# A change to a kernel

A Trainium2 kernel in Tile. Each change is traced through the code before it is run; then its result is given, and at the end why.

## The inputs

From the reference program:

~~~python
D_MODEL = 1024
BATCH = 1
SEQ = 512
DEPTH = 2
MEM_LEN = 256
EPS = 1e-6
NEG_INF = -1e30
FORCE_SCORE = 1e4
CONV_CH = 512
CONV_WIDTH = 31
NSA_HEADS = 8
NSA_KV_GROUPS = 2
NSA_HEAD_DIM = 64
CMP_BLOCK = 32
CMP_STRIDE = 16
CMP_HIDDEN = 256
SLC_BLOCK = 64
N_SELECT = 16
WINDOW = 512
NSA_QBLOCK = 64
MLA_HEADS = 4
Q_RANK = 384
KV_RANK = 256
QK_NOPE = 128
QK_ROPE = 64
V_DIM = 128
ROPE_THETA = 10000.0
ATTN_QBLOCK = 128
REL_BUCKETS = 32
REL_MAX_DIST = 128
XATTN_HEADS = 4
XATTN_HEAD_DIM = 128
FFN_HIDDEN = -(-8 * D_MODEL // (3 * 256)) * 256
IN_SIZES = (2 * CONV_CH, NSA_HEADS * NSA_HEAD_DIM, 6 * NSA_KV_GROUPS * NSA_HEAD_DIM, 3 * NSA_HEADS, Q_RANK, KV_RANK, QK_ROPE, 3 * D_MODEL)
IN_COLS = 2 * CONV_CH + NSA_HEADS * NSA_HEAD_DIM + 6 * NSA_KV_GROUPS * NSA_HEAD_DIM + 3 * NSA_HEADS + Q_RANK + KV_RANK + QK_ROPE + 3 * D_MODEL
kernel_name = 'hybrid_conformer_nsa_mla_block'
~~~

The reference program's inputs, by name, type and shape:

~~~text
x: float32 [1, 512, 1024]
mem: float32 [1, 256, 1024]
positions: int32 [1, 512]
rel_bias: float32 [32, 8]
norm_mix: float32 [2, 1024]
norm_xattn: float32 [2, 1024]
norm_mem: float32 [2, 1024]
norm_ffn: float32 [2, 1024]
norm_final: float32 [1024]
w_in: float32 [2, 1024, 6104]
conv_w: float32 [2, 31, 512]
conv_b: float32 [2, 512]
conv_ln_g: float32 [2, 512]
conv_ln_b: float32 [2, 512]
w_branch_conv: float32 [2, 512, 1024]
cmp_pos_k: float32 [2, 32, 64]
cmp_w1_k: float32 [2, 2048, 256]
cmp_b1_k: float32 [2, 256]
cmp_w2_k: float32 [2, 256, 64]
cmp_pos_v: float32 [2, 32, 64]
cmp_w1_v: float32 [2, 2048, 256]
cmp_b1_v: float32 [2, 256]
cmp_w2_v: float32 [2, 256, 64]
w_branch_nsa: float32 [2, 512, 1024]
mla_norm_q: float32 [2, 384]
mla_norm_kv: float32 [2, 256]
w_uq: float32 [2, 384, 768]
w_ukv: float32 [2, 256, 1024]
w_branch_mla: float32 [2, 512, 1024]
w_out: float32 [2, 1024, 1024]
w_xq: float32 [2, 1024, 512]
w_xkv: float32 [2, 1024, 1024]
w_xo: float32 [2, 512, 1024]
w_gate_up: float32 [2, 1024, 5632]
w_down: float32 [2, 2816, 1024]
~~~

## The kernel

This version passes the check below. Parts that the changes do not touch are left out, as marked.

~~~python
import math
from contextlib import ExitStack
import concourse.bass as bass
import concourse.tile as tile
from concourse import mybir
from concourse._compat import with_exitstack
F32 = mybir.dt.float32
F32R = mybir.dt.float32r
I32 = mybir.dt.int32
AF = mybir.ActivationFunctionType
OP = mybir.AluOpType
PSUM = bass.MemoryType.PSUM
DRAM = bass.MemoryType.DRAM
L = 2
T = 512
D = 1024
NT = T // 128
KD = D // 128
MEM = 256
EPS = 1e-6
NEG = -1e30
CH = 512
TAPS = 31
HEADS = 8
NCMP = 31
FFN = 2816
NBIAS = 640
Z_A, Z_B, Z_Q = 0, 512, 1024
Z_KC, Z_VC, Z_KS, Z_VS, Z_KW, Z_VW = 1536, 1664, 1792, 1920, 2048, 2176
Z_G, Z_CQ, Z_CKV, Z_KR = 2304, 2328, 2712, 2968
Z_M = 3032
def pieces(value, bits, n):
    out = []
    for _ in range(n - 1):
        e = math.frexp(value)[1]
        step = 2.0 ** (e - bits)
        part = math.floor(value / step) * step
        out.append(part)
        value -= part
    return out + [value]
@with_exitstack
def kernel_body(ctx, tc, x, mem, positions, rel_bias, norm_mix, norm_xattn, norm_mem, norm_ffn, norm_final,
# ... lines 43 to 45 left out
                      w_xq, w_xkv, w_xo, w_gate_up, w_down,
                      c_ident, c_flip, c_onehot, c_freq, out, dbg=None):
    nc = tc.nc
    cst = ctx.enter_context(tc.tile_pool(name="cst", bufs=1))
    sb = ctx.enter_context(tc.tile_pool(name="sb", bufs=1))
    ps = ctx.enter_context(tc.tile_pool(name="ps", bufs=1, space=PSUM))
    dr = ctx.enter_context(tc.tile_pool(name="dr", bufs=1, space=DRAM))
    BUFS = {"op": 32, "P": 6, "PTh": 2, "PTl": 2, "raw": 2, "wh": 3, "wl": 3, "o8": 2, "u": 2, "ca": 4, "BT": 1,
            "st": 16, "gB": 1, "vec": 1, "b1": 1, "h1": 2, "kc": 1, "vc": 1, "g24": 1}
    PBUFS = {"mm": 3, "pv": 1, "s": 2, "t": 2}
    def new(tag, shape=(128, 512), dt=F32, name=None):
        return sb.tile(list(shape), dt, name=name or tag, tag=tag, bufs=BUFS[tag])
    def bank(tag, name=None):
        return ps.tile([128, 512], F32, name=name or f"ps_{tag}", tag=tag, bufs=PBUFS[tag])
    def f(ap):
        return ap.bitcast(F32)
    def mm3(o, lh, ll, rh, rl, start, stop):
        nc.tensor.matmul(o, lh, rh, start=start, stop=False)
        nc.tensor.matmul(o, lh, rl, start=False, stop=False)
        nc.tensor.matmul(o, ll, rh, start=False, stop=stop)
    def hilo(hi, lo, src, scale=None):
        if scale is None:
            nc.scalar.copy(hi, src)
            nc.vector.tensor_tensor(lo, src, f(hi), op=OP.subtract)
        else:
            nc.scalar.activation(hi, src, AF.Copy, scale=scale)
            nc.vector.scalar_tensor_tensor(lo, src, scale, f(hi), op0=OP.mult, op1=OP.subtract)
    def load(parts):
        raw = new("raw", (128, 2048))
        for view, src in parts(raw):
            nc.sync.dma_start(view, src)
        return raw
    def unit(src, shape):
        n = math.prod(shape)
        h = new("wh", (128, 1024), F32R)
        l = new("wl", (128, 1024), F32R)
        names = " ".join("abc"[:len(shape)])
        kw = dict(zip("abc", shape))
        hv = h[:, :n].rearrange(f"p ({names}) -> p {names}", **kw) if len(shape) > 1 else h[:, :n]
        lv = l[:, :n].rearrange(f"p ({names}) -> p {names}", **kw) if len(shape) > 1 else l[:, :n]
        hilo(hv, lv, src)
        return hv, lv
    def fm_blocks(w, cols, kt):
        per = 2048 // (kt * 128)
        for i in range(0, len(cols), per):
            c = cols[i:i + per]
            n = len(c)
            def parts(raw):
                rv = raw[:, :kt * n * 128].rearrange("p (k c) -> p k c", k=kt)
                j = 0
                while j < n:
                    e = j + 1
                    while e < n and c[e] == c[e - 1] + 128:
                        e += 1
                    yield (rv[:, :, j * 128:e * 128],
                           w[:, c[j]:c[j] + (e - j) * 128].rearrange("(k p) c -> p k c", p=128))
                    j = e
            raw = load(parts)
            rv = raw[:, :kt * n * 128].rearrange("p (k c) -> p k c", k=kt)
            for j in range(n):
                yield unit(rv[:, :, j * 128:(j + 1) * 128], (kt, 128))
    def fm_gemm(o, wu, xs, kt, cols=((0, 512),)):
        wh, wl = wu
        for c0, c1 in cols:
            for k in range(kt):
                xh, xl = xs(k)
                mm3(o[:, c0:c1], wh[:, k, :], wl[:, k, :], xh[:, c0:c1], xl[:, c0:c1], k == 0, k == kt - 1)
    ident = cst.tile([128, 128], F32, name="ident")
    nc.scalar.dma_start(ident, c_ident)
    mhalf = cst.tile([128, 4], F32, name="mhalf")
    nc.vector.memset(mhalf, -0.5)
    zero1 = cst.tile([128, 1], F32, name="zero1")
    nc.vector.memset(zero1, 0.0)
    xd = dr.tile([T, D], F32, name="xd")
    bd = dr.tile([2, 128, 4, 512], F32, name="bd")
    vd = dr.tile([HEADS, NBIAS], F32, name="vd")
    hTh = cst.tile([128, KD, T], F32R, name="hTh")
    hTl = cst.tile([128, KD, T], F32R, name="hTl")
    def hx(k):
        return hTh[:, k, :], hTl[:, k, :]
    def rows_bcast(src, n):
        return bass.AP(tensor=src.tensor, offset=src.offset, ap=[[0, 128], [1, n]])
    def load_gain(vec):
        g = new("gB", (128, D))
        nc.scalar.dma_start(g, rows_bcast(vec, D))
        return g
    def rstd_of(ss, n):
        r = new("st", (128, 8), name="rs")
        if n == 2:
            nc.vector.scalar_tensor_tensor(r[:, 0:1], ss[:, 0:1], EPS, ss[:, 1:2], op0=OP.add, op1=OP.add)
        else:
            nc.vector.tensor_scalar(r[:, 0:1], ss[:, 0:1], EPS, None, op0=OP.add)
        nc.gpsimd.tensor_tensor(r[:, 1:2], r[:, 0:1], mhalf[:, 0:1], op=OP.pow)
        return r[:, 1:2]
    def norm_rows(halves, g):
        ss = new("st", (128, 8), name="ss")
# ... lines 142 to 149 left out
        return hn
    def turn(src, n):
        tp = bank("t")
        for c in range(n):
            nc.tensor.transpose(tp[:, c * 128:(c + 1) * 128], src[:, c * 128:(c + 1) * 128], ident)
        return tp
    def norm_to_hT(halves, g, t):
        for i, h in enumerate(norm_rows(halves, g)):
            tp = turn(h, 4).rearrange("p (k c) -> p k c", k=4)
            hilo(hTh[:, 4 * i:4 * i + 4, t * 128:(t + 1) * 128], hTl[:, 4 * i:4 * i + 4, t * 128:(t + 1) * 128], tp)
    def show(name, ap, view=None):
        if dbg is not None and name in dbg:
            dst = dbg[name] if view is None else view(dbg[name])
            nc.gpsimd.dma_start(dst, ap)
    cosT = cst.tile([128, NT, 32], F32, name="cosT")
    sinT = cst.tile([128, NT, 32], F32, name="sinT")
    nsinT = cst.tile([128, NT, 32], F32, name="nsinT")
    def rotary_tables():
        pi = cst.tile([128, NT], I32, name="pos_i")
        nc.scalar.dma_start(pi, positions.rearrange("o (t p) -> p (o t)", p=128))
        fq = cst.tile([128, 32], F32, name="freq")
        nc.scalar.dma_start(fq, c_freq)
        pf = cst.tile([128, NT], F32, name="pos_f")
        nc.vector.tensor_copy(pf, pi)
        a = new("P", name="ang")[:, 0:128].rearrange("p (t d) -> p t d", t=NT)
        k = new("P", name="turns")[:, 0:128].rearrange("p (t d) -> p t d", t=NT)
        for t in range(NT):
            nc.vector.tensor_scalar(a[:, t, :], fq, pf[:, t:t + 1], None, op0=OP.mult)
        magic = 1.5 * 2.0 ** 23
        for e in (17, 6, 0):
            period = 2.0 * math.pi * 2.0 ** e
            nc.vector.tensor_scalar(k, a, 1.0 / period, magic, op0=OP.mult, op1=OP.add)
            nc.vector.tensor_scalar(k, k, magic, None, op0=OP.subtract)
            for c in pieces(period, 11, 4):
                nc.vector.scalar_tensor_tensor(a, k, -c, a, op0=OP.mult, op1=OP.add)
        lim = 3.1415925
        nc.vector.tensor_scalar(a, a, lim, -lim, op0=OP.min, op1=OP.max)
        nc.scalar.activation(sinT, a, AF.Sin)
        nc.vector.tensor_scalar(nsinT, sinT, -1.0, None, op0=OP.mult)
        nc.vector.tensor_scalar(a, a, math.pi / 2, None, op0=OP.add)
        nc.vector.tensor_scalar(k, a, math.pi, -2.0 * math.pi, op0=OP.is_gt, op1=OP.mult)
        nc.vector.tensor_tensor(a, a, k, op=OP.add)
        nc.vector.tensor_scalar(a, a, lim, -lim, op0=OP.min, op1=OP.max)
        nc.scalar.activation(cosT, a, AF.Sin)
    def bias_tables():
        rb = new("st", (128, 8), name="rb")[0:33]
        nc.vector.memset(rb, NEG)
        nc.scalar.dma_start(rb[0:32], rel_bias)
        oh = new("gB", (128, D), name="oh")[0:33, 0:NBIAS]
        nc.scalar.dma_start(oh, c_onehot)
        flip = new("vec", (128, 256), name="flip")[:, 0:128]
        nc.scalar.dma_start(flip, c_flip)
        for c0, c1 in ((0, 512), (512, NBIAS)):
            v = bank("mm")
            nc.tensor.matmul(v[0:HEADS, 0:c1 - c0], rb, oh[:, c0:c1], start=True, stop=True)
            s = new("P", name="vs")
            nc.vector.tensor_copy(s[0:HEADS, 0:c1 - c0], v[0:HEADS, 0:c1 - c0])
            nc.scalar.dma_start(vd[:, c0:c1], s[0:HEADS, 0:c1 - c0])
        for h in range(HEADS):
            r = new("P", name="br")
            nc.sync.dma_start(r, bass.AP(tensor=vd.tensor, offset=vd.offset + h * NBIAS, ap=[[1, 128], [1, 512]]))
            b = bank("mm")
            nc.tensor.matmul(b, flip, r, start=True, stop=True)
            s = new("P", name="bs")
            nc.vector.tensor_copy(s, b)
            nc.scalar.dma_start(bd[h // 4, :, h % 4, :], s)
    seen = cst.tile([128, 1], F32, name="seen")
    nc.gpsimd.memset(seen, 1.0)
    nc.gpsimd.affine_select(out=seen, in_=seen, pattern=[[0, 1]], compare_op=OP.is_ge, fill=0.0, base=-31,
                            channel_multiplier=1)
    def tm_accs(tags):
        return [bank(tag) for tag in tags]
    def tm_gemm(accs, units, ks, kt, tail):
        units = list(units) if tail is None else units
        held = []
        i = 0
        def run(group, t):
            for k, wh, wl in group:
                xh, xl = ks(k)
                xh, xl = xh[:, t * 128:(t + 1) * 128], xl[:, t * 128:(t + 1) * 128]
                o = accs[t][:, 0:wh.shape[-1]]
                nc.tensor.matmul(o, xh, wh, start=k == 0, stop=False)
                nc.tensor.matmul(o, xh, wl, start=False, stop=False)
                nc.tensor.matmul(o, xl, wh, start=False, stop=k == kt - 1)
        total = None
        for group in units:
            held.append(group)
            if len(held) > tail:
                g = held.pop(0)
                for t in range(NT):
                    run(g, t)
        for t in range(NT):
            for g in held:
                run(g, t)
            yield t
    def stack_q(dst, src, odd, scale):
        a, b = (slice(64, 128), slice(0, 64)) if odd else (slice(0, 64), slice(64, 128))
        nc.scalar.activation(dst[a], src[a], AF.Copy, scale=scale)
        nc.vector.scalar_tensor_tensor(dst[b], src[a], scale, f(dst[a]), op0=OP.mult, op1=OP.subtract)
    def stack_k(da, db, src, second):
        r = slice(64, 128) if second else slice(0, 64)
        o = slice(0, 64) if second else slice(64, 128)
        nc.scalar.copy(da[r], src[r])
        nc.scalar.copy(da[o], src[r])
        nc.vector.tensor_tensor(db[r], src[r], f(da[r]), op=OP.subtract)
        nc.vector.tensor_tensor(db[o], src[r], f(da[r]), op=OP.subtract)
    def mix(l, x_src, g_mix, x_now):
        W = w_in[l]
        v1 = new("vec", (128, 256), name="v1")
        for m in range(4):
            nc.scalar.dma_start(v1[m * TAPS:(m + 1) * TAPS, 0:128], conv_w[l, :, m * 128:(m + 1) * 128])
        for i, vec in enumerate((conv_b, conv_ln_g, conv_ln_b)):
            nc.scalar.dma_start(v1[i * 4:i * 4 + 4, 128:256], vec[l].rearrange("(m p) -> m p", p=128))
        for i, vec in enumerate((cmp_pos_k, cmp_pos_v)):
            nc.scalar.dma_start(v1[12 + 16 * i:28 + 16 * i, 128:256], vec[l].rearrange("(k q) d -> k (q d)", q=2))
        gL = new("gB", (128, D), name="gL")
        nc.scalar.dma_start(gL[:, 0:384], rows_bcast(mla_norm_q[l], 384))
        nc.scalar.dma_start(gL[:, 384:640], rows_bcast(mla_norm_kv[l], 256))
        for t in range(NT):
            norm_to_hT(x_now(t), g_mix, t)
        show(f"hT{l}", f(hTh))
        if l == 0:
            rotary_tables()
        tv = bank("t")
        nc.tensor.transpose(tv[:, 0:124], v1[0:124, 0:128], ident[0:124, 0:124])
        nc.tensor.transpose(tv[:, 124:168], v1[0:44, 128:256], ident[0:44, 0:44])
        vT = cst.tile([128, 168], F32, name=f"vT{l}")
        nc.vector.tensor_scalar(vT[:, 0:124], tv[:, 0:124], 0.5, None, op0=OP.mult)
        nc.vector.tensor_copy(vT[:, 124:168], tv[:, 124:168])
        cw = vT[:, 0:124].rearrange("p (m j) -> p m j", m=4)
        cb, lg, lb = vT[:, 124:128], vT[:, 128:132], vT[:, 132:136]
        pos2 = [vT[:, 136:152], vT[:, 152:168]]
        g24 = new("g24", (128, NT, 24))
        cqT = [(new("op", dt=F32R), new("op", dt=F32R)) for _ in range(3)]
        krot = new("P", name="krot")
        def x_units(n, cols):
            w = sum(c1 - c0 for c0, c1 in cols)
            for k0 in range(0, KD, 4):
                def parts(raw):
                    rv = raw[:, :4 * w].rearrange("p (k c) -> p k c", k=4)
                    j = 0
                    for c0, c1 in cols:
                        yield (rv[:, :, j:j + c1 - c0],
                               W[k0 * 128:(k0 + 4) * 128, c0:c1].rearrange("(k p) c -> p k c", p=128))
                        j += c1 - c0
                rv = load(parts)[:, :4 * w].rearrange("p (k c) -> p k c", k=4)
                for k in range(0, 4, 2):
                    h, lo = unit(rv[:, k:k + 2, :], (2, w))
                    yield [(k0 + k + i, h[:, i, :], lo[:, i, :]) for i in range(2)]
        def latent(src, n, g, dst, t):
            ss = new("st", (128, 8), name="ss")
            cn = new("P", name="cn")
            nc.scalar.activation(cn[:, 0:n], src, AF.Square, scale=n ** -0.5, accum_out=ss[:, 0:1])
            r = rstd_of(ss, 1)
            nc.vector.scalar_tensor_tensor(cn[:, 0:n], src, r, g, op0=OP.mult, op1=OP.mult)
            tp = turn(cn, n // 128)
            for k in range(n // 128):
                s = slice(t * 128, (t + 1) * 128)
                hilo(dst[k][0][:, s], dst[k][1][:, s], tp[:, k * 128:(k + 1) * 128])
        def rope(dst, src, n, t):
            s4 = src.rearrange("p h (q d) -> p h q d", q=2)
            d4 = dst.rearrange("p h (q d) -> p h q d", q=2)
            tmp = new("P", name="rt")
            nc.vector.tensor_tensor(tmp[:, 0:n * 64].rearrange("p (h d) -> p h d", d=32),
                                    src.rearrange("p h (q d) -> p (h q) d", q=2),
                                    cosT[:, t, None, :].to_broadcast([128, 2 * n, 32]), op=OP.mult)
            nc.vector.tensor_tensor(d4[:, :, 0, :], s4[:, :, 1, :],
                                    nsinT[:, t, None, :].to_broadcast([128, n, 32]), op=OP.mult)
            nc.vector.tensor_tensor(d4[:, :, 1, :], s4[:, :, 0, :],
                                    sinT[:, t, None, :].to_broadcast([128, n, 32]), op=OP.mult)
            nc.vector.tensor_tensor(dst, dst, tmp[:, 0:n * 64].rearrange("p (h d) -> p h d", h=n), op=OP.add)
        accs = tm_accs(("mm", "mm", "mm", "pv"))
        for t in tm_gemm(accs, x_units(472, ((Z_G, Z_CKV), (Z_KR, Z_M))), hx, KD, 2):
            a = accs[t]
            nc.scalar.activation(g24[:, t, :], a[:, 0:24], AF.Tanh, scale=0.5)
            nc.vector.tensor_scalar(g24[:, t, :], g24[:, t, :], 1.0, 0.5, op0=OP.add, op1=OP.mult)
            rope(krot[:, t * 64:(t + 1) * 64].rearrange("p (h d) -> p h d", h=1),
                 a[:, 408:472].rearrange("p (h d) -> p h d", h=1), 1, t)
            latent(a[:, 24:408], 384, gL[:, 0:384], cqT, t)
        kpe = (new("op", dt=F32R), new("op", dt=F32R))
        tp = bank("t")
        for t in range(NT):
            nc.tensor.transpose(tp[0:64, t * 128:(t + 1) * 128], krot[:, t * 64:(t + 1) * 64], ident)
        stack_k(kpe[0], kpe[1], tp, False)
        ckvT = [(new("op", dt=F32R), new("op", dt=F32R)) for _ in range(2)]
        V = [[new("op", dt=F32R) for g in range(2)] for b in range(2)]
        Vv = [[V[b][g].rearrange("p (j c) -> p j c", j=4) for g in range(2)] for b in range(2)]
        accs = tm_accs(("mm", "mm", "mm", "pv"))
        for t in tm_gemm(accs, x_units(512, ((Z_VS, Z_KW), (Z_VW, Z_G), (Z_CKV, Z_KR))), hx, KD, 2):
            a = accs[t]
            for b in range(2):
                for g in range(2):
                    o = b * 128 + g * 64
                    hilo(Vv[b][g][:, t, 0:64], Vv[b][g][:, t, 64:128], a[:, o:o + 64])
            latent(a[:, 256:512], 256, gL[:, 384:640], ckvT, t)
        X = []
        K2 = [[None, None], [None, None]]
        Q2 = [None] * HEADS
        cols = [Z_KC, Z_VC, Z_KS, Z_KW] + [Z_Q + 128 * i for i in range(4)]
        for i, wu in enumerate(fm_blocks(W, cols, KD)):
            p = bank("mm")
            fm_gemm(p, wu, hx, KD)
            if i < 2:
                xt = new("o8", (128, 2, 16, 64), F32R, name="xt")
                for g in range(2):
                    xf = new("P", name="xf")
                    xv = xf[:, 0:496].rearrange("p (k c) -> p k c", k=16)
                    r = slice(g * 64, g * 64 + 64)
                    for q in range(2):
                        o = slice(q * 64, q * 64 + 64)
                        base = p[r]
                        view = bass.AP(tensor=base.tensor, offset=base.offset + q,
# ... lines 362 to 375 left out
        kc = new("kc", (128, 2, 2, 32), F32R)
        nc.vector.memset(f(kc), 0.0)
        vc = new("vc", (32, 2, 128), F32R)
        nc.vector.memset(f(vc), 0.0)
        def w2_parts(w, reps):
            def parts(raw):
                rv = raw[:, :reps * 128].rearrange("p (k r c) -> p k r c", k=2, r=reps)
                for r in range(reps):
                    yield rv[:, :, r, :], w.rearrange("(k p) c -> p k c", p=128)
            return parts
        for i, (w1, xt) in enumerate(((cmp_w1_k[l], X[0]), (cmp_w1_v[l], X[1]))):
            p = bank("mm")
            n = 2 * NCMP
            for k0 in range(0, 16, 8):
                raw = load(lambda raw: [(raw.rearrange("p (k c) -> p k c", k=8),
                                         w1[k0 * 128:(k0 + 8) * 128, :].rearrange("(k p) c -> p k c", p=128))])
                rv = raw.rearrange("p (k c) -> p k c", k=8)
                for k1 in range(0, 8, 4):
                    wh, wl = unit(rv[:, k1:k1 + 4, :], (4, 256))
                    for k2 in range(4):
                        k = k0 + k1 + k2
                        mm3(p[0:n, 0:256], xt[:, 0, k, 0:n], xt[:, 1, k, 0:n], wh[:, k2, :], wl[:, k2, :],
                            k == 0, k == 15)
            b1 = new("b1", (64, 256))
            vec = (cmp_b1_k, cmp_b1_v)[i]
            nc.scalar.dma_start(b1, bass.AP(tensor=vec.tensor, offset=vec[l].offset, ap=[[0, 64], [1, 256]]))
            h1 = new("h1", (64, 256))
            u = new("h1", (64, 256), name="gu")
            nc.vector.tensor_tensor(h1[0:n], p[0:n, 0:256], b1[0:n], op=OP.add)
            nc.vector.tensor_tensor(u[0:n], h1[0:n], h1[0:n], op=OP.mult)
            nc.vector.tensor_scalar(u[0:n], u[0:n], 0.044715, 1.0, op0=OP.mult, op1=OP.add)
            nc.vector.tensor_tensor(u[0:n], u[0:n], h1[0:n], op=OP.mult)
            nc.scalar.activation(u[0:n], u[0:n], AF.Tanh, scale=math.sqrt(2.0 / math.pi))
            nc.vector.scalar_tensor_tensor(h1[0:n], u[0:n], 1.0, h1[0:n], op0=OP.add, op1=OP.mult)
            tp = bank("t")
            for k in range(2):
                nc.tensor.transpose(tp[:, k * 64:k * 64 + n], h1[0:n, k * 128:(k + 1) * 128], ident[0:n, 0:n])
            hT = new("h1", (128, 2, 2, 64), F32R, name="h1T")
            tv = tp[:, 0:128].rearrange("p (k c) -> p k c", k=2)[:, :, 0:n]
            hilo(hT[:, 0, :, 0:n], hT[:, 1, :, 0:n], tv, 0.5)
            if i == 0:
                raw2 = load(w2_parts(cmp_w2_k[l], 2))
                w2k = unit(raw2[:, 0:256].rearrange("p (k c) -> p k c", k=2), (2, 128))
                o = bank("mm")
                for k in range(2):
                    mm3(o[:, 0:n], w2k[0][:, k, :], w2k[1][:, k, :], hT[:, 0, k, 0:n], hT[:, 1, k, 0:n],
                        k == 0, k == 1)
                ov = o[:, 0:n].rearrange("p (g c) -> p g c", g=2)
                hilo(kc[:, 0, :, 0:NCMP], kc[:, 1, :, 0:NCMP], ov)
            else:
                raw2 = load(w2_parts(cmp_w2_v[l], 1))
                w2v = unit(raw2[:, 0:128].rearrange("p (k c) -> p k c", k=2), (2, 64))
                o = bank("mm")
                for g in range(2):
                    c = slice(g * NCMP, (g + 1) * NCMP)
                    for k in range(2):
                        mm3(o[0:NCMP, g * 64:(g + 1) * 64], hT[:, 0, k, c], hT[:, 1, k, c], w2v[0][:, k, :],
                            w2v[1][:, k, :], k == 0, k == 1)
                ov = o[0:NCMP, 0:128].rearrange("p (g c) -> p g c", g=2)
                hilo(vc[0:NCMP, :, 0:64], vc[0:NCMP, :, 64:128], ov)
        if l == 0:
            bias_tables()
        o_nsa = new("o8", (128, 4, T), name="o_nsa")
        for g in range(2):
            BT = new("BT", (128, 4, 512))
            nc.sync.dma_start(BT, bd[g])
            for i in range(NT):
                n = (i + 1) * 128
                q = slice(i * 128, (i + 1) * 128)
                pv = bank("pv")
                gates = g24[:, i, g * 12:(g + 1) * 12].rearrange("p (h b) -> p h b", b=3)
                first = True
                nb = 8 * (i + 1) - 1
                S = bank("s")
# ... lines 450 to 453 left out
                A = new("P", name="Pc")
# ... lines 455 to 478 left out
                for b in range(2):
# ... lines 480 to 482 left out
                    P = []
                    for h in range(4):
                        S = bank("s")
# ... lines 486 to 515 left out
        for m in range(4):
# ... lines 517 to 526 left out
            us.append(u)
            c = new("ca", name="ca")
            us[m] = (u, c)
            tc.cur_priority += 100000
            nc.vector.tensor_scalar(c, u[:, 0:T], cw[:, m, 0:1], cb[:, m:m + 1], op0=OP.mult, op1=OP.add)
            for j in range(1, TAPS):
                nc.vector.scalar_tensor_tensor(c, u[:, j:j + T], cw[:, m, j:j + 1], c, op0=OP.mult, op1=OP.add)
            tc.cur_priority -= 100000
        kn = [None] * 4
        Vm = [None] * NT
        raw = load(lambda raw: [(raw.rearrange("p (k c) -> p k c", k=2),
                                 w_ukv[l].rearrange("(k p) c -> p k c", p=128))])
        rv = raw.rearrange("p (k h c) -> p k h c", k=2, h=4)
        wkh = new("wh", (128, 1024), F32R), new("wl", (128, 1024), F32R)
        wvh = new("wh", (128, 1024), F32R), new("wl", (128, 1024), F32R)
        for k in range(2):
            for w, c0 in ((wkh, 0), (wvh, 128)):
                hilo(w[0][:, k * 512:(k + 1) * 512].rearrange("p (h c) -> p h c", h=4),
                     w[1][:, k * 512:(k + 1) * 512].rearrange("p (h c) -> p h c", h=4), rv[:, k, :, c0:c0 + 128])
        for h in range(4):
            p = bank("mm")
            for k in range(2):
                c = slice(k * 512 + h * 128, k * 512 + (h + 1) * 128)
                mm3(p, wkh[0][:, c], wkh[1][:, c], ckvT[k][0], ckvT[k][1], k == 0, k == 1)
            kn[h] = (new("op", dt=F32R), new("op", dt=F32R))
            hilo(kn[h][0], kn[h][1], p)
        for t in range(NT):
            p = bank("mm")
            s = slice(t * 128, (t + 1) * 128)
            for k in range(2):
                c = slice(k * 512, (k + 1) * 512)
                mm3(p, ckvT[k][0][:, s], ckvT[k][1][:, s], wvh[0][:, c], wvh[1][:, c], k == 0, k == 1)
            Vm[t] = (new("op", dt=F32R), new("op", dt=F32R))
            hilo(Vm[t][0], Vm[t][1], p)
        wq = w_uq[l].rearrange("(k p) (h c) -> p k h c", p=128, h=4)
        raw = load(lambda raw: [(raw[:, k * 256:(k + 1) * 256].rearrange("p (h c) -> p h c", h=4),
                                 wq[:, k, :, 128:192]) for k in range(3)])
        wp = unit(raw[:, 0:768].rearrange("p (k c) -> p k c", k=3), (3, 256))
        qrot = []
        for t in range(NT):
            p = bank("mm")
            s = slice(t * 128, (t + 1) * 128)
            for k in range(3):
                mm3(p[:, 0:256], cqT[k][0][:, s], cqT[k][1][:, s], wp[0][:, k, :], wp[1][:, k, :], k == 0, k == 2)
            qr = new("P", name="qr")
            rope(qr[:, 0:256].rearrange("p (h d) -> p h d", h=4), p[:, 0:256].rearrange("p (h d) -> p h d", h=4), 4, t)
            qrot.append(qr)
        qpe = [None] * 4
        for m in range(2):
            tp = bank("t")
            for t in range(NT):
                nc.tensor.transpose(tp[:, t * 128:(t + 1) * 128], qrot[t][:, m * 128:(m + 1) * 128], ident)
            for o in range(2):
                qpe[2 * m + o] = new("op", dt=F32R)
                stack_q(qpe[2 * m + o], tp, o == 1, 1.0)
        qn = [None] * 4
        for h0 in range(0, 4, 2):
# ... lines 584 to 586 left out
            for h in range(h0, h0 + 2):
                p = bank("mm")
                c = slice((h - h0) * 128, (h - h0 + 1) * 128)
                for k in range(3):
                    mm3(p, wn[0][:, k, c], wn[1][:, k, c], cqT[k][0], cqT[k][1], k == 0, k == 2)
                qn[h] = (new("op", dt=F32R), new("op", dt=F32R))
                hilo(qn[h][0], qn[h][1], p)
        sc = (128 + 64) ** -0.5
        o_mla = new("o8", (128, 4, T), name="o_mla")
        mask = new("BT", (128, 4, 512), name="mask")[:, 0, :]
        nc.gpsimd.memset(mask, 0.0)
        nc.gpsimd.affine_select(out=mask, in_=mask, pattern=[[-1, 512]], compare_op=OP.is_ge, fill=NEG, base=384,
                                channel_multiplier=1)
        for h in range(4):
            P = []
            for i in range(NT):
                n = (i + 1) * 128
                q = slice(i * 128, (i + 1) * 128)
                S = bank("s")
                o = S[:, 0:n]
                nc.tensor.matmul(o, qn[h][0][:, q], kn[h][0][:, 0:n], start=True, stop=False)
                nc.tensor.matmul(o, qn[h][0][:, q], kn[h][1][:, 0:n], start=False, stop=False)
                nc.tensor.matmul(o, qn[h][1][:, q], kn[h][0][:, 0:n], start=False, stop=False)
                nc.tensor.matmul(o, qpe[h][:, q], kpe[0][:, 0:n], start=False, stop=False)
                nc.tensor.matmul(o, qpe[h][:, q], kpe[1][:, 0:n], start=False, stop=True)
                p = new("P")
                s = new("st", (128, 8), name="s1")
                nc.vector.tensor_tensor_reduce(out=p[:, 0:n], in0=o, in1=mask[:, 512 - n:512], scale=-sc,
                                               scalar=-NEG, op0=OP.add, op1=OP.min, accum_out=s[:, 0:1])
                nc.scalar.activation(p[:, 0:n], p[:, 0:n], AF.Exp, bias=s[:, 0:1], scale=-1.0, accum_out=s[:, 1:2])
                nc.vector.reciprocal(s[:, 2:3], s[:, 1:2])
                nc.scalar.activation(p[:, 0:n], p[:, 0:n], AF.Copy, scale=s[:, 2:3])
                P.append(p)
            pv = bank("pv")
            for j in range(NT):
                tp = bank("t")
# ... lines 623 to 631 left out
        def split4(src):
            r = []
            for k in range(4):
                r.append((new("op", dt=F32R), new("op", dt=F32R)))
                hilo(r[k][0], r[k][1], src[:, k, :])
            return r
        def gates_of(b):
            for wu in fm_blocks(W, [Z_M + b * D + 128 * m for m in range(KD)], KD):
                p = bank("mm")
                fm_gemm(p, wu, hx, KD)
                yield p
# ... lines 643 to 665 left out
        cn = []
# ... lines 667 to 714 left out
    def row_units(w, kt):
        for k0 in range(0, kt, 2):
            raw = load(lambda raw: [(raw.rearrange("p (k c) -> p k c", k=2),
                                     w[k0 * 128:(k0 + 2) * 128, :].rearrange("(k p) c -> p k c", p=128))])
            for k in range(2):
                h, lo = unit(raw[:, k * 1024:(k + 1) * 1024], (1024,))
                yield k0 + k, h, lo
    def residual(acts, kt, w, xs, after, tail=2):
        tags = ("t", "t", "s", "s", "mm", "mm", "mm", "pv")
        accs = [bank(tag) for tag in tags]
        held = []
        def run(group, t):
            for c in range(2):
                for k, wh, wl in group:
                    xh, xl = acts(k)
                    s = slice(t * 128, (t + 1) * 128)
                    o = accs[2 * t + c]
                    r = slice(c * 512, (c + 1) * 512)
                    nc.tensor.matmul(o, xh[:, s], wh[:, r], start=k == 0, stop=False)
                    nc.tensor.matmul(o, xh[:, s], wl[:, r], start=False, stop=False)
                    nc.tensor.matmul(o, xl[:, s], wh[:, r], start=False, stop=k == kt - 1)
# ... lines 736 to 746 left out
    def load_x(src):
        xs = []
        for t in range(NT):
            hs = []
            for c in range(2):
                h = new("op", name="x")
                nc.sync.dma_start(h, src[t * 128:(t + 1) * 128, c * 512:(c + 1) * 512])
                hs.append(h)
            xs.append(hs)
        return xs
# ... lines 757 to 760 left out
    for l in range(L):
# ... lines 762 to 776 left out
        def mx(k):
            return [w[:, (k % 2) * 256:(k % 2 + 1) * 256] for w in mT[k // 2]]
# ... lines 779 to 782 left out
        for h, wu in enumerate(fm_blocks(w_xkv[l], [128 * h for h in range(4)], KD)):
# ... lines 784 to 806 left out
        for wu in fm_blocks(w_xq[l], [128 * h for h in range(4)], KD):
# ... lines 808 to 812 left out
        sc = 128 ** -0.5
        ox = []
        for m in range(2):
            P = []
            for i in range(NT):
                q = slice(i * 128, (i + 1) * 128)
                S = bank("s")
# ... lines 820 to 837 left out
            for o in range(2):
# ... lines 839 to 849 left out
                ox.append((new("op", dt=F32R, name="ox"), new("op", dt=F32R, name="ox")))
                hilo(ox[h][0], ox[h][1], pv)
        residual(lambda k: ox[k], 4, w_xo[l], xs, lambda t: norm_to_hT(xs[t], g_f, t))
        show(f"xx{l}_0", xs[0][0])
        last = l == L - 1
        g_next = load_gain(norm_final if last else norm_mix[l + 1])
        act = []
        homes = ["op"] * 12 + ["o8"] * 4 + ["BT"] * 2 + ["ca"] * 2 + ["PT"] * 2
        shared = {}
        def act_slots(m):
            home = homes[m]
            if home == "PT":
                return new("PTh", dt=F32R, name="ah"), new("PTl", dt=F32R, name="al")
            if home in ("o8", "BT"):
                i = shared.setdefault(home, [None, 0])
                r = []
                for _ in range(2):
                    if i[0] is None:
                        i[0], i[1] = new(home, (128, 4, 512), F32R, name="a4"), 0
                    r.append(i[0][:, i[1], :])
                    i[1] += 1
                    if i[1] == 4:
                        i[0] = None
                return r
            return new(home, dt=F32R, name="ah"), new(home, dt=F32R, name="al")
        cols = []
# ... lines 876 to 878 left out
        for i, wu in enumerate(fm_blocks(w_gate_up[l], cols, KD)):
# ... lines 880 to 893 left out
            def after(t):
                for c in range(2):
                    nc.scalar.dma_start(xd[t * 128:(t + 1) * 128, c * 512:(c + 1) * 512], xs[t][c])
        else:
            def after(t):
                for c, h in enumerate(norm_rows(xs[t], g_next)):
                    nc.sync.dma_start(out[0, t * 128:(t + 1) * 128, c * 512:(c + 1) * 512], h)
# ... lines 901 to 903 left out
_INS = ['x', 'mem', 'positions', 'rel_bias', 'norm_mix', 'norm_xattn', 'norm_mem', 'norm_ffn', 'norm_final',
# ... lines 905 to 908 left out
_OUTS = [((1, T, D), 'float32')]
# ... lines 910 to 928 left out
def kernel(**inputs):
# ... lines 930 to 937 left out
    for name, a in given.items():
        a = _np.ascontiguousarray(a)
        arrays[f"in_{name}_dram"] = a
        args.append(nc.dram_tensor(f"in_{name}_dram", a.shape, _mybir.dt.from_np(a.dtype), kind="ExternalInput").ap())
    for i, (shape, dtype) in enumerate(_OUTS):
        dt = _mybir.dt.from_np(_np.dtype(dtype))
        args.append(nc.dram_tensor(f"out_{i}_dram", shape, dt, kind="ExternalOutput").ap())
# ... lines 945 to 949 left out
~~~

## The check

Each version is built for the chip and then run in the instruction-level simulator with its race detector on. The run must end, and the outputs must be finite and agree with the reference within bounds. A version can fail by a data race, a semaphore race, a deadlock, NaN or inf, wrong values, a read of memory that it has not written, or a refusal by the build. The simulator fills memory that was never written with NaN and refuses most reads of bytes that still belong to an earlier tile. Tile gives a tile its slot at its first write; tiles of one tag take their slots in the order in which the code first writes them, while other ready work may be reordered; a deadlock over slots is found when the kernel is built.

## Change 1, to the kernel above

~~~diff
--- before.py
+++ after.py
@@ -50,8 +50,8 @@
     sb = ctx.enter_context(tc.tile_pool(name="sb", bufs=1))
     ps = ctx.enter_context(tc.tile_pool(name="ps", bufs=1, space=PSUM))
     dr = ctx.enter_context(tc.tile_pool(name="dr", bufs=1, space=DRAM))
-    BUFS = {"op": 32, "P": 6, "PTh": 2, "PTl": 2, "raw": 2, "wh": 3, "wl": 3, "o8": 2, "u": 2, "ca": 4, "BT": 1,
-            "st": 16, "gB": 1, "vec": 1, "b1": 1, "h1": 2, "kc": 1, "vc": 1, "g24": 1}
+    BUFS = {"op": 28, "P": 6, "PTh": 2, "PTl": 2, "raw": 2, "wh": 3, "wl": 3, "o8": 2, "u": 2, "ca": 4, "BT": 1,
+            "st": 16, "gB": 1, "vec": 1, "b1": 1, "h1": 2, "kc": 1, "vc": 1, "g24": 1, "w2": 1, "rt": 1, "sq": 3, "rst": 1}
     PBUFS = {"mm": 3, "pv": 1, "s": 2, "t": 2}
     def new(tag, shape=(128, 512), dt=F32, name=None):
         return sb.tile(list(shape), dt, name=name or tag, tag=tag, bufs=BUFS[tag])
@@ -85,6 +85,12 @@
         lv = l[:, :n].rearrange(f"p ({names}) -> p {names}", **kw) if len(shape) > 1 else l[:, :n]
         hilo(hv, lv, src)
         return hv, lv
+    def unit2(src, shape):
+        n = math.prod(shape)
+        w = new("w2", (128, 2, 256), F32R)
+        v = [w[:, i, :n].rearrange("p (a b) -> p a b", a=shape[0]) for i in range(2)]
+        hilo(v[0], v[1], src)
+        return v
     def fm_blocks(w, cols, kt):
         per = 2048 // (kt * 128)
         for i in range(0, len(cols), per):
@@ -112,7 +118,9 @@
                 mm3(o[:, c0:c1], wh[:, k, :], wl[:, k, :], xh[:, c0:c1], xl[:, c0:c1], k == 0, k == kt - 1)
     ident = cst.tile([128, 128], F32, name="ident")
     nc.scalar.dma_start(ident, c_ident)
-    mhalf = cst.tile([128, 4], F32, name="mhalf")
+    ones = cst.tile([128, 128], F32, name="ones")
+    nc.vector.memset(ones, 1.0)
+    mhalf = cst.tile([128, 8], F32, name="mhalf")
     nc.vector.memset(mhalf, -0.5)
     zero1 = cst.tile([128, 1], F32, name="zero1")
     nc.vector.memset(zero1, 0.0)
@@ -195,22 +203,22 @@
         rb = new("st", (128, 8), name="rb")[0:33]
         nc.vector.memset(rb, NEG)
         nc.scalar.dma_start(rb[0:32], rel_bias)
-        oh = new("gB", (128, D), name="oh")[0:33, 0:NBIAS]
-        nc.scalar.dma_start(oh, c_onehot)
         flip = new("vec", (128, 256), name="flip")[:, 0:128]
         nc.scalar.dma_start(flip, c_flip)
         for c0, c1 in ((0, 512), (512, NBIAS)):
-            v = bank("mm")
-            nc.tensor.matmul(v[0:HEADS, 0:c1 - c0], rb, oh[:, c0:c1], start=True, stop=True)
-            s = new("P", name="vs")
+            oh = new("ca", name="oh")
+            nc.scalar.dma_start(oh[0:33, 0:c1 - c0], c_onehot[:, c0:c1])
+            v = bank("s")
+            nc.tensor.matmul(v[0:HEADS, 0:c1 - c0], rb, oh[0:33, 0:c1 - c0], start=True, stop=True)
+            s = new("ca", name="vs")
             nc.vector.tensor_copy(s[0:HEADS, 0:c1 - c0], v[0:HEADS, 0:c1 - c0])
             nc.scalar.dma_start(vd[:, c0:c1], s[0:HEADS, 0:c1 - c0])
         for h in range(HEADS):
-            r = new("P", name="br")
-            nc.sync.dma_start(r, bass.AP(tensor=vd.tensor, offset=vd.offset + h * NBIAS, ap=[[1, 128], [1, 512]]))
-            b = bank("mm")
+            r = new("ca", name="br")
+            nc.scalar.dma_start(r, bass.AP(tensor=vd.tensor, offset=vd.offset + h * NBIAS, ap=[[1, 128], [1, 512]]))
+            b = bank("s")
             nc.tensor.matmul(b, flip, r, start=True, stop=True)
-            s = new("P", name="bs")
+            s = new("ca", name="bs")
             nc.vector.tensor_copy(s, b)
             nc.scalar.dma_start(bd[h // 4, :, h % 4, :], s)
     seen = cst.tile([128, 1], F32, name="seen")
@@ -262,26 +270,28 @@
             nc.scalar.dma_start(v1[i * 4:i * 4 + 4, 128:256], vec[l].rearrange("(m p) -> m p", p=128))
         for i, vec in enumerate((cmp_pos_k, cmp_pos_v)):
             nc.scalar.dma_start(v1[12 + 16 * i:28 + 16 * i, 128:256], vec[l].rearrange("(k q) d -> k (q d)", q=2))
-        gL = new("gB", (128, D), name="gL")
-        nc.scalar.dma_start(gL[:, 0:384], rows_bcast(mla_norm_q[l], 384))
-        nc.scalar.dma_start(gL[:, 384:640], rows_bcast(mla_norm_kv[l], 256))
+        nc.scalar.dma_start(v1[44:47, 128:256], mla_norm_q[l].rearrange("(k p) -> k p", p=128))
+        nc.scalar.dma_start(v1[47:49, 128:256], mla_norm_kv[l].rearrange("(k p) -> k p", p=128))
         for t in range(NT):
             norm_to_hT(x_now(t), g_mix, t)
         show(f"hT{l}", f(hTh))
         if l == 0:
             rotary_tables()
+            bias_tables()
         tv = bank("t")
         nc.tensor.transpose(tv[:, 0:124], v1[0:124, 0:128], ident[0:124, 0:124])
-        nc.tensor.transpose(tv[:, 124:168], v1[0:44, 128:256], ident[0:44, 0:44])
-        vT = cst.tile([128, 168], F32, name=f"vT{l}")
+        nc.tensor.transpose(tv[:, 124:173], v1[0:49, 128:256], ident[0:49, 0:49])
+        vT = cst.tile([128, 176], F32, name=f"vT{l}")
         nc.vector.tensor_scalar(vT[:, 0:124], tv[:, 0:124], 0.5, None, op0=OP.mult)
-        nc.vector.tensor_copy(vT[:, 124:168], tv[:, 124:168])
+        nc.vector.tensor_copy(vT[:, 124:173], tv[:, 124:173])
         cw = vT[:, 0:124].rearrange("p (m j) -> p m j", m=4)
         cb, lg, lb = vT[:, 124:128], vT[:, 128:132], vT[:, 132:136]
         pos2 = [vT[:, 136:152], vT[:, 152:168]]
+        gl = vT[:, 168:173]
         g24 = new("g24", (128, NT, 24))
-        cqT = [(new("op", dt=F32R), new("op", dt=F32R)) for _ in range(3)]
         krot = new("P", name="krot")
+        V = [[new("op", dt=F32R) for g in range(2)] for b in range(2)]
+        Vv = [[V[b][g].rearrange("p (j c) -> p j c", j=4) for g in range(2)] for b in range(2)]
         def x_units(n, cols):
             w = sum(c1 - c0 for c0, c1 in cols)
             for k0 in range(0, KD, 4):
@@ -296,20 +306,10 @@
                 for k in range(0, 4, 2):
                     h, lo = unit(rv[:, k:k + 2, :], (2, w))
                     yield [(k0 + k + i, h[:, i, :], lo[:, i, :]) for i in range(2)]
-        def latent(src, n, g, dst, t):
-            ss = new("st", (128, 8), name="ss")
-            cn = new("P", name="cn")
-            nc.scalar.activation(cn[:, 0:n], src, AF.Square, scale=n ** -0.5, accum_out=ss[:, 0:1])
-            r = rstd_of(ss, 1)
-            nc.vector.scalar_tensor_tensor(cn[:, 0:n], src, r, g, op0=OP.mult, op1=OP.mult)
-            tp = turn(cn, n // 128)
-            for k in range(n // 128):
-                s = slice(t * 128, (t + 1) * 128)
-                hilo(dst[k][0][:, s], dst[k][1][:, s], tp[:, k * 128:(k + 1) * 128])
         def rope(dst, src, n, t):
             s4 = src.rearrange("p h (q d) -> p h q d", q=2)
             d4 = dst.rearrange("p h (q d) -> p h q d", q=2)
-            tmp = new("P", name="rt")
+            tmp = new("rt", (128, 256))
             nc.vector.tensor_tensor(tmp[:, 0:n * 64].rearrange("p (h d) -> p h d", d=32),
                                     src.rearrange("p h (q d) -> p (h q) d", q=2),
                                     cosT[:, t, None, :].to_broadcast([128, 2 * n, 32]), op=OP.mult)
@@ -319,34 +319,28 @@
                                     sinT[:, t, None, :].to_broadcast([128, n, 32]), op=OP.mult)
             nc.vector.tensor_tensor(dst, dst, tmp[:, 0:n * 64].rearrange("p (h d) -> p h d", h=n), op=OP.add)
         accs = tm_accs(("mm", "mm", "mm", "pv"))
-        for t in tm_gemm(accs, x_units(472, ((Z_G, Z_CKV), (Z_KR, Z_M))), hx, KD, 2):
+        for t in tm_gemm(accs, x_units(344, ((Z_VS, Z_KW), (Z_VW, Z_CQ), (Z_KR, Z_M))), hx, KD, 2):
             a = accs[t]
-            nc.scalar.activation(g24[:, t, :], a[:, 0:24], AF.Tanh, scale=0.5)
+            nc.scalar.activation(g24[:, t, :], a[:, 256:280], AF.Tanh, scale=0.5)
             nc.vector.tensor_scalar(g24[:, t, :], g24[:, t, :], 1.0, 0.5, op0=OP.add, op1=OP.mult)
+            for b in range(2):
+                for g in range(2):
+                    o = b * 128 + g * 64
+                    hilo(Vv[b][g][:, t, 0:64], Vv[b][g][:, t, 64:128], a[:, o:o + 64])
             rope(krot[:, t * 64:(t + 1) * 64].rearrange("p (h d) -> p h d", h=1),
-                 a[:, 408:472].rearrange("p (h d) -> p h d", h=1), 1, t)
-            latent(a[:, 24:408], 384, gL[:, 0:384], cqT, t)
+                 a[:, 280:344].rearrange("p (h d) -> p h d", h=1), 1, t)
         kpe = (new("op", dt=F32R), new("op", dt=F32R))
         tp = bank("t")
         for t in range(NT):
             nc.tensor.transpose(tp[0:64, t * 128:(t + 1) * 128], krot[:, t * 64:(t + 1) * 64], ident)
         stack_k(kpe[0], kpe[1], tp, False)
-        ckvT = [(new("op", dt=F32R), new("op", dt=F32R)) for _ in range(2)]
-        V = [[new("op", dt=F32R) for g in range(2)] for b in range(2)]
-        Vv = [[V[b][g].rearrange("p (j c) -> p j c", j=4) for g in range(2)] for b in range(2)]
-        accs = tm_accs(("mm", "mm", "mm", "pv"))
-        for t in tm_gemm(accs, x_units(512, ((Z_VS, Z_KW), (Z_VW, Z_G), (Z_CKV, Z_KR))), hx, KD, 2):
-            a = accs[t]
-            for b in range(2):
-                for g in range(2):
-                    o = b * 128 + g * 64
-                    hilo(Vv[b][g][:, t, 0:64], Vv[b][g][:, t, 64:128], a[:, o:o + 64])
-            latent(a[:, 256:512], 256, gL[:, 384:640], ckvT, t)
         X = []
         K2 = [[None, None], [None, None]]
         Q2 = [None] * HEADS
         cols = [Z_KC, Z_VC, Z_KS, Z_KW] + [Z_Q + 128 * i for i in range(4)]
-        for i, wu in enumerate(fm_blocks(W, cols, KD)):
+        blocks = fm_blocks(W, cols, KD)
+        def nsa_block(i):
+            wu = next(blocks)
             p = bank("mm")
             fm_gemm(p, wu, hx, KD)
             if i < 2:
@@ -383,9 +377,11 @@
                 for r in range(reps):
                     yield rv[:, :, r, :], w.rearrange("(k p) c -> p k c", p=128)
             return parts
-        for i, (w1, xt) in enumerate(((cmp_w1_k[l], X[0]), (cmp_w1_v[l], X[1]))):
+        n = 2 * NCMP
+        def compress_in(i):
+            w1 = (cmp_w1_k[l], cmp_w1_v[l])[i]
+            xt = X[i]
             p = bank("mm")
-            n = 2 * NCMP
             for k0 in range(0, 16, 8):
                 raw = load(lambda raw: [(raw.rearrange("p (k c) -> p k c", k=8),
                                          w1[k0 * 128:(k0 + 8) * 128, :].rearrange("(k p) c -> p k c", p=128))])
@@ -396,6 +392,8 @@
                         k = k0 + k1 + k2
                         mm3(p[0:n, 0:256], xt[:, 0, k, 0:n], xt[:, 1, k, 0:n], wh[:, k2, :], wl[:, k2, :],
                             k == 0, k == 15)
+            return p
+        def compress_out(i, p):
             b1 = new("b1", (64, 256))
             vec = (cmp_b1_k, cmp_b1_v)[i]
             nc.scalar.dma_start(b1, bass.AP(tensor=vec.tensor, offset=vec[l].offset, ap=[[0, 64], [1, 256]]))
@@ -415,8 +413,8 @@
             hilo(hT[:, 0, :, 0:n], hT[:, 1, :, 0:n], tv, 0.5)
             if i == 0:
                 raw2 = load(w2_parts(cmp_w2_k[l], 2))
-                w2k = unit(raw2[:, 0:256].rearrange("p (k c) -> p k c", k=2), (2, 128))
-                o = bank("mm")
+                w2k = unit2(raw2[:, 0:256].rearrange("p (k c) -> p k c", k=2), (2, 128))
+                o = bank("s")
                 for k in range(2):
                     mm3(o[:, 0:n], w2k[0][:, k, :], w2k[1][:, k, :], hT[:, 0, k, 0:n], hT[:, 1, k, 0:n],
                         k == 0, k == 1)
@@ -424,8 +422,8 @@
                 hilo(kc[:, 0, :, 0:NCMP], kc[:, 1, :, 0:NCMP], ov)
             else:
                 raw2 = load(w2_parts(cmp_w2_v[l], 1))
-                w2v = unit(raw2[:, 0:128].rearrange("p (k c) -> p k c", k=2), (2, 64))
-                o = bank("mm")
+                w2v = unit2(raw2[:, 0:128].rearrange("p (k c) -> p k c", k=2), (2, 64))
+                o = bank("s")
                 for g in range(2):
                     c = slice(g * NCMP, (g + 1) * NCMP)
                     for k in range(2):
@@ -433,8 +431,14 @@
                             w2v[1][:, k, :], k == 0, k == 1)
                 ov = o[0:NCMP, 0:128].rearrange("p (g c) -> p g c", g=2)
                 hilo(vc[0:NCMP, :, 0:64], vc[0:NCMP, :, 64:128], ov)
-        if l == 0:
-            bias_tables()
+        nsa_block(0)
+        nsa_block(1)
+        c0 = compress_in(0)
+        c1 = compress_in(1)
+        for i in range(2, 8):
+            nsa_block(i)
+        compress_out(0, c0)
+        compress_out(1, c1)
         o_nsa = new("o8", (128, 4, T), name="o_nsa")
         for g in range(2):
             BT = new("BT", (128, 4, 512))
@@ -532,6 +536,38 @@
             for j in range(1, TAPS):
                 nc.vector.scalar_tensor_tensor(c, u[:, j:j + T], cw[:, m, j:j + 1], c, op0=OP.mult, op1=OP.add)
             tc.cur_priority -= 100000
+        lat = []
+        sq = []
+        for i, wu in enumerate(fm_blocks(W, [Z_CQ, Z_CQ + 128, Z_CQ + 256, Z_CKV, Z_CKV + 128], KD)):
+            p = bank("mm")
+            fm_gemm(p, wu, hx, KD)
+            q = new("sq", name="sq")
+            nc.scalar.activation(q, p, AF.Square, scale=(384 if i < 3 else 256) ** -0.5)
+            sq.append(q)
+            lat.append((new("op", dt=F32R), new("op", dt=F32R)))
+            hilo(lat[i][0], lat[i][1], p, gl[:, i:i + 1])
+            if i in (2, 4):
+                if i == 2:
+                    means = bank("mm")
+                for t in range(NT):
+                    o = means[:, (i > 2) * 4 + t:(i > 2) * 4 + t + 1]
+                    for k, q in enumerate(sq):
+                        nc.tensor.matmul(o, q[:, t * 128:(t + 1) * 128], ones[:, 0:1], start=k == 0,
+                                         stop=k == len(sq) - 1)
+                sq = []
+        cqT, ckvT = lat[:3], lat[3:]
+        rst = new("rst", (128, 16))
+        nc.vector.tensor_scalar(rst[:, 8:16], means[:, 0:8], EPS, None, op0=OP.add)
+        nc.gpsimd.tensor_tensor(rst[:, 0:8], rst[:, 8:16], mhalf, op=OP.pow)
+        sc = (128 + 64) ** -0.5
+        nc.vector.tensor_scalar(rst[:, 8:12], rst[:, 0:4], -sc, None, op0=OP.mult)
+        dg = new("sq", name="dg")
+        for t in range(NT):
+            nc.vector.tensor_scalar(dg[:, t * 128:(t + 1) * 128], ident, rst[:, 4 + t:5 + t], None, op0=OP.mult)
+        p = bank("mm")
+        nc.tensor.matmul(p, ones, dg, start=True, stop=True)
+        rk = new("sq", name="rk")
+        nc.scalar.copy(rk, p)
         kn = [None] * 4
         Vm = [None] * NT
         raw = load(lambda raw: [(raw.rearrange("p (k c) -> p k c", k=2),
@@ -549,7 +585,9 @@
                 c = slice(k * 512 + h * 128, k * 512 + (h + 1) * 128)
                 mm3(p, wkh[0][:, c], wkh[1][:, c], ckvT[k][0], ckvT[k][1], k == 0, k == 1)
             kn[h] = (new("op", dt=F32R), new("op", dt=F32R))
-            hilo(kn[h][0], kn[h][1], p)
+            kf = new("sq", name="kf")
+            nc.vector.tensor_tensor(kf, p, rk, op=OP.mult)
+            hilo(kn[h][0], kn[h][1], kf)
         for t in range(NT):
             p = bank("mm")
             s = slice(t * 128, (t + 1) * 128)
@@ -557,7 +595,7 @@
                 c = slice(k * 512, (k + 1) * 512)
                 mm3(p, ckvT[k][0][:, s], ckvT[k][1][:, s], wvh[0][:, c], wvh[1][:, c], k == 0, k == 1)
             Vm[t] = (new("op", dt=F32R), new("op", dt=F32R))
-            hilo(Vm[t][0], Vm[t][1], p)
+            hilo(Vm[t][0], Vm[t][1], p, rst[:, 4 + t:5 + t])
         wq = w_uq[l].rearrange("(k p) (h c) -> p k h c", p=128, h=4)
         raw = load(lambda raw: [(raw[:, k * 256:(k + 1) * 256].rearrange("p (h c) -> p h c", h=4),
                                  wq[:, k, :, 128:192]) for k in range(3)])
@@ -568,12 +606,14 @@
             s = slice(t * 128, (t + 1) * 128)
             for k in range(3):
                 mm3(p[:, 0:256], cqT[k][0][:, s], cqT[k][1][:, s], wp[0][:, k, :], wp[1][:, k, :], k == 0, k == 2)
-            qr = new("P", name="qr")
-            rope(qr[:, 0:256].rearrange("p (h d) -> p h d", h=4), p[:, 0:256].rearrange("p (h d) -> p h d", h=4), 4, t)
+            if t % 2 == 0:
+                qr2 = new("sq", name="qr")
+            qr = qr2[:, (t % 2) * 256:(t % 2 + 1) * 256]
+            rope(qr.rearrange("p (h d) -> p h d", h=4), p[:, 0:256].rearrange("p (h d) -> p h d", h=4), 4, t)
             qrot.append(qr)
         qpe = [None] * 4
         for m in range(2):
-            tp = bank("t")
+            tp = bank("mm")
             for t in range(NT):
                 nc.tensor.transpose(tp[:, t * 128:(t + 1) * 128], qrot[t][:, m * 128:(m + 1) * 128], ident)
             for o in range(2):
@@ -591,7 +631,6 @@
                     mm3(p, wn[0][:, k, c], wn[1][:, k, c], cqT[k][0], cqT[k][1], k == 0, k == 2)
                 qn[h] = (new("op", dt=F32R), new("op", dt=F32R))
                 hilo(qn[h][0], qn[h][1], p)
-        sc = (128 + 64) ** -0.5
         o_mla = new("o8", (128, 4, T), name="o_mla")
         mask = new("BT", (128, 4, 512), name="mask")[:, 0, :]
         nc.gpsimd.memset(mask, 0.0)
@@ -611,7 +650,8 @@
                 nc.tensor.matmul(o, qpe[h][:, q], kpe[1][:, 0:n], start=False, stop=True)
                 p = new("P")
                 s = new("st", (128, 8), name="s1")
-                nc.vector.tensor_tensor_reduce(out=p[:, 0:n], in0=o, in1=mask[:, 512 - n:512], scale=-sc,
+                nc.vector.tensor_tensor_reduce(out=p[:, 0:n], in0=o, in1=mask[:, 512 - n:512],
+                                               scale=rst[:, 8 + i:9 + i],
                                                scalar=-NEG, op0=OP.add, op1=OP.min, accum_out=s[:, 0:1])
                 nc.scalar.activation(p[:, 0:n], p[:, 0:n], AF.Exp, bias=s[:, 0:1], scale=-1.0, accum_out=s[:, 1:2])
                 nc.vector.reciprocal(s[:, 2:3], s[:, 1:2])
@@ -854,7 +894,7 @@
         last = l == L - 1
         g_next = load_gain(norm_final if last else norm_mix[l + 1])
         act = []
-        homes = ["op"] * 12 + ["o8"] * 4 + ["BT"] * 2 + ["ca"] * 2 + ["PT"] * 2
+        homes = ["op"] * 10 + ["sq", "u"] + ["o8"] * 4 + ["BT"] * 2 + ["ca"] * 2 + ["PT"] * 2
         shared = {}
         def act_slots(m):
             home = homes[m]
~~~

### Trace

1. The diff, in order.
 - `BUFS`: "op" 32 to 28; new tags w2 (1), rt (1), sq (3), rst (1).
 - `unit2`: one (128, 2, 256) F32R tile under w2.
 - New `ones` [128,128]; `mhalf` widens to 8 columns.
 - `bias_tables`: `oh`, `vs`, `br`, `bs` move to "ca", banks to "s", DMA to the scalar queue; it is called earlier.
 - `gL` goes; the gains go to `v1` rows 44..48 and `vT` columns 168..172 as `gl`.
 - `cqT`, `ckvT` and `latent` leave the first part; `V` moves up; one token-major gemm of width 344 remains.
 - `rope` takes tmp from rt.
 - `nsa_block`, `compress_in`, `compress_out` replace the loops; `c0`, `c1` hold "mm" banks.
 - After the conv: `lat`, `sq`, `means`, `rst`, `dg`, `rk`.
 - `kn`, `Vm` and the scores receive the rstd factors; `qr2` is packed under sq; the qpe turn uses "mm".
 - `homes`: ten "op", one "sq", one "u".

2. SBUF space. op gives back 4 × 2048 = 8192 B per partition. Added: sq 6144, w2 2048, rt 1024, ones 512, rst 64, mhalf 16, vT 2 × 32. That is about +1.7 KB net. The full total cannot be formed, as some tile shapes are in the lines left out.

3. Are the gains transposed correctly? `v1[44:47, 128:256]` holds 384 values as 3 rows and `v1[47:49]` holds 256 as 2. `transpose(tv[:, 124:173], v1[0:49, 128:256], ident[0:49, 0:49])` puts row 44 at column 168, row 48 at 172. Rows 0..11 and 12..43 are filled by the other DMAs, so no unwritten row is read. `vT[:, 168:173]` matches, and its copy ends at 173.

4. Columns of the 344 gemm: Z_VS..Z_KW is 128, Z_VW..Z_CQ is 128 + 24, Z_KR..Z_M is 64; sum 344. V lies at 0..255, gates at 256:280, rope at 280:344. The code reads exactly these.

5. Does the reordered compression read a rebound name? `n = 2 * NCMP` is 62 and a free variable of both functions. Both calls of `compress_out` precede the NSA loop that sets `n = (i + 1) * 128`, so 62 holds. `blocks` yields two units per raw: blocks 0 and 1 share one, then `compress_in` loads others, then `next(blocks)` for block 2 loads afresh. X has both entries before `compress_in(1)`.

6. Banks there: "mm" has 3. `c0` and `c1` hold two while blocks 2..7 pass one by one through the third; each block's bank is freed by its evacuation. Slots come from a free pool. `compress_out` takes "t" and "s" only, and frees c0 and c1. Nothing circular.

7. Bias tables: `oh` and `vs` twice, then `br` and `bs` eight times, over four "ca" slots; each is released after its matmul, copy or DMA. `oh[0:33, 0:c1 - c0]` is written before the matmul reads the same extent. The vd and bd round trips are tile dependencies through DRAM.

8. sq slots: q0, q1, q2 fill three and are freed by the four groups of `means` matmuls. q3, q4 follow, then dg, rk. `kf` rotates over the other two while rk lives; two `qr2` tiles follow. At most three live at once.

9. `means`: each column group is opened with `start=k == 0` and finished before the next opens. The PSUM page of the Trainium skill states that a first_mm matmul clears the bits over the bank and quadrants but not the data, so columns 0..3 survive while 4..7 are formed. `means` holds one "mm" bank; p for i = 3 and 4 use the other two.

10. Algebra. Square with scale n^-0.5, summed over feature partitions, gives the mean square per token on partitions. `rst[:, 0:8]` is (mean + EPS)^-0.5, q at 0..3 and kv at 4..7. `ones` times `dg` repeats the token's kv factor over all partitions at column t*128 + j, as kn needs. Vm has tokens on partitions and takes `rst[:, 4 + t:5 + t]`. The q factor enters the score row as `rst[:, 8 + i:9 + i]`; rope is linear. The sums agree. Whether `tensor_tensor_reduce` takes a [P, 1] scale is not stated; in principle a Vector operand may be a pointer scalar.

11. "op" slots at NSA: V 4, kpe 2, K2 presumably 4 pairs = 8, Q2 8. That is 22, below 28. V, K2 and Q2 die with NSA, and later demands can wait for that.

12. "op" slots in the MLA part, in code order. Long-lived: kpe 2 (`qpe[h][:, q], kpe[0][:, 0:n]` for every head).
 - `lat.append((new("op"...), new("op"...)))` five times: 10, running total 12. cqT is 6 of them, ckvT 4.
 - `kn[h]` four pairs: 8, total 20.
 - `Vm[t]` four pairs: 8, total 28. Exactly full if ckvT is counted with Vm[3]; but ckvT is last read by the last Vm matmul, which comes before Vm[3] is written. It fits.
 - After Vm[3] the ckvT 4 are freed: 24.
 - `qpe[2 * m + o] = new("op", dt=F32R)`: 4, total 28.
 - `qn[h] = (new("op"...), new("op"...))`: qn[0] asks for the 29th.

13. Can anything of the 28 be released before qn[0] is written? Taken one owner at a time:
 - kn, qpe and kpe are read by the score matmuls, which also read `qn[h]`; head 0 needs qn[0] first, and the others need later qn tiles, which follow in tag order.
 - Vm is consumed after the probabilities P, which need scores. The lines that read Vm (623 to 631) are left out, but it has no other purpose than the value product, which follows P.
 - cqT is read by the qn matmuls of all four heads: `mm3(p, wn[0][:, k, c], wn[1][:, k, c], cqT[k][0], cqT[k][1], ...)`.

14. Could the four qn matmul groups all run ahead into PSUM and so free cqT? Each takes `bank("mm")` and is freed by `hilo(qn[h][0], qn[h][1], p)`. "mm" has 3 banks. Heads 0, 1 and 2 could fill them; head 3 needs head 0's bank, which waits for qn[0]'s hilo, which waits for an "op" slot, which waits for cqT's last reader, head 3. The cycle closes.

15. Is the count at odds with the earlier 32? There the same moment held 28 as well (kpe 2, cqT 6, kn 8, Vm 8, qpe 4), leaving 4 slots: qn[0] and qn[1]. Head 0's scores could then be reordered ahead, freeing kn[0], qn[0], qpe[0] for qn[2]. Cutting 4 slots removes precisely that room, while moving `lat` later saves nothing at this point.

16. Remaining: `homes` has 10 pairs in "op" = 20 beside 8 xs tiles = 28, with pairs in sq (3) and u (2). This is the peak that 28 was fitted to; the MLA peak is higher.

17. Weighing. The arithmetic and the PSUM reordering close. The scale operand of `tensor_tensor_reduce` and the space total stay open but show no fault. The shortage of one "op" slot at qn[0] holds on every schedule, since no owner can release before it. The forecast is a slot deadlock, found at build.

Verdict before the run: it deadlocks (chance of passing: 5 in 100).

### Result

The version deadlocked.

~~~text
DeadlockException: Deadlock detected!
Tile gB_5022 (needed by I-5023, InstDMACopy from kernel.py::138) is waiting for a slot of tag 'gB' (without tag= or offset=, a tile's tag is its name) of pool 'sb' (bufs=1); all of that tag's slots are held by gB_4948.
Tile b1_9140 (needed by I-9141, InstDMACopy from kernel.py::399) is waiting for a slot of tag 'b1' (without tag= or offset=, a tile's tag is its name) of pool 'sb' (bufs=1); all of that tag's slots are held by b1_9109.
Tile op_3125 (needed by I-3127, InstTensorCopy from kernel.py::68) is waiting for a slot of tag 'op' (without tag= or offset=, a tile's tag is its name) of pool 'sb' (bufs=28); all of that tag's slots are held by op_2723, op_2724, op_2758, op_2759, op_2795, op_2796, op_2926, op_2927, op_2939, op_2940, op_2952, op_2953, op_2965, op_2966, op_2978, op_2979, op_2989, op_2990, op_3000, op_3001, op_3011, op_3012, op_3090, op_3093, op_3101, op_3104, op_520, op_521.
Tile wh_3619 (needed by I-3621, InstTensorCopy from kernel.py::68) is waiting for a slot of tag 'wh' (without tag= or offset=, a tile's tag is its name) of pool 'sb' (bufs=3); all of that tag's slots are held by wh_3147, wh_3555, wh_3586.
Tile ps_mm_3165 (needed by I-3166, InstMatmult from kernel.py::63) is waiting for a slot of tag 'mm' of pool 'ps' (bufs=3); all of that tag's slots are held by ps_mm_3115, ps_mm_3129, ps_mm_3151.
Tile raw_3745 (needed by I-3746, InstDMACopy from kernel.py::76) is waiting for a slot of tag 'raw' (without tag= or offset=, a tile's tag is its name) of pool 'sb' (bufs=2); all of that tag's slots are held by raw_3617, raw_3681.
If the tiles on a line above must be live at the same time, raise bufs= for their tag or give some of them another tag.
  line 985, in kernel: with _tile.TileContext(nc) as tc:
~~~

## Why change 1 failed

Another version passed the same check. Against the failing version:

~~~diff
--- before.py
+++ after.py
@@ -50,7 +50,7 @@
     sb = ctx.enter_context(tc.tile_pool(name="sb", bufs=1))
     ps = ctx.enter_context(tc.tile_pool(name="ps", bufs=1, space=PSUM))
     dr = ctx.enter_context(tc.tile_pool(name="dr", bufs=1, space=DRAM))
-    BUFS = {"op": 28, "P": 6, "PTh": 2, "PTl": 2, "raw": 2, "wh": 3, "wl": 3, "o8": 2, "u": 2, "ca": 4, "BT": 1,
+    BUFS = {"op": 32, "P": 6, "PTh": 2, "PTl": 2, "raw": 2, "wh": 3, "wl": 3, "o8": 1, "u": 2, "ca": 4, "BT": 1,
             "st": 16, "gB": 1, "vec": 1, "b1": 1, "h1": 2, "kc": 1, "vc": 1, "g24": 1, "w2": 1, "rt": 1, "sq": 3, "rst": 1}
     PBUFS = {"mm": 3, "pv": 1, "s": 2, "t": 2}
     def new(tag, shape=(128, 512), dt=F32, name=None):
@@ -344,7 +344,7 @@
             p = bank("mm")
             fm_gemm(p, wu, hx, KD)
             if i < 2:
-                xt = new("o8", (128, 2, 16, 64), F32R, name="xt")
+                xt = new(("o8", "BT")[i], (128, 2, 16, 64), F32R, name="xt")
                 for g in range(2):
                     xf = new("P", name="xf")
                     xv = xf[:, 0:496].rearrange("p (k c) -> p k c", k=16)
@@ -631,8 +631,8 @@
                     mm3(p, wn[0][:, k, c], wn[1][:, k, c], cqT[k][0], cqT[k][1], k == 0, k == 2)
                 qn[h] = (new("op", dt=F32R), new("op", dt=F32R))
                 hilo(qn[h][0], qn[h][1], p)
-        o_mla = new("o8", (128, 4, T), name="o_mla")
-        mask = new("BT", (128, 4, 512), name="mask")[:, 0, :]
+        o_mla = new("BT", (128, 4, T), name="o_mla")
+        mask = new("sq", name="mask")
         nc.gpsimd.memset(mask, 0.0)
         nc.gpsimd.affine_select(out=mask, in_=mask, pattern=[[-1, 512]], compare_op=OP.is_ge, fill=NEG, base=384,
                                 channel_multiplier=1)
@@ -894,7 +894,7 @@
         last = l == L - 1
         g_next = load_gain(norm_final if last else norm_mix[l + 1])
         act = []
-        homes = ["op"] * 10 + ["sq", "u"] + ["o8"] * 4 + ["BT"] * 2 + ["ca"] * 2 + ["PT"] * 2
+        homes = ["op"] * 12 + ["sq", "u"] + ["o8"] * 2 + ["BT"] * 2 + ["ca"] * 2 + ["PT"] * 2
         shared = {}
         def act_slots(m):
             home = homes[m]
~~~

The rule is in the settled behaviour of Tile and the message: a tile holds its slot until its last reader, and "op" has 28 slots. When `qn[0]` is first written, the message's 28 holders match, in the order of its list, cqT 6, kn 8, Vm 8, qpe 4 (`op_3090`, `op_3093`, `op_3101`, `op_3104`) and kpe 2 (`op_520`, `op_521`). kn, qpe, kpe and Vm wait for scores, which need qn. cqT's last reader is the qn matmul group of head 3. Banks `ps_mm_3115`, `ps_mm_3129`, `ps_mm_3151` are likely heads 0, 1 and 2; each waits for `hilo(qn[h][0], qn[h][1], p)`. Head 3 (`ps_mm_3165`, `I-3166`) needs a bank, and `op_3125` (`I-3127`) needs a slot: a cycle. The lines on wh, raw, gB and b1 are likely followers.

The cause is `"op": 28`. With `"op": 32`, qn[0] and qn[1] fit (28 + 4), their banks are freed, head 3 gets one, cqT's 6 slots return and the rest fits: a cure. `"o8": 1` pays for it: 4 × 2048 B against one 8192 B tile. Hence the second `xt` and `o_mla` move to "BT", `mask` to "sq", and `homes` is recast to 12 "op" and 2 "o8" pairs.

On a chip. The build stops while the instructions are being ordered, so no program exists and nothing reaches a chip.

The trace in hindsight. The forecast was right, by steps 12 to 14: the running total 2, 12, 20, 28, 24, 28 recounts exactly and matches the holders, and the three-bank cycle matches the mm line.

Step 17 is false in "The shortage of one "op" slot": `qn[0]` is a pair, so two were missing. Step 15's route, "Head 0's scores could then be reordered ahead", is a guess; with 32 the nearer release is cqT, once qn[0] and qn[1] free two banks.

Step 11's K2 count and step 13's Vm readers rest on left-out lines; the holders agree on Vm. The passing version keeps `scale=rst[:, 8 + i:9 + i]`, and its changed "op" and "o8" sums are equal in bytes, so both open doubts of step 17 close.

To carry over. When a change lowers a tag's `bufs`, recount the live tiles at each later peak, not only at the one the new number was fitted to. Check whether the tiles that would release slots depend on PSUM banks whose evacuation needs that same tag.
